# A change to a kernel

A Trainium2 kernel in Tile. Each change is traced through the code before it is run; then its result is given, and at the end why.

## The inputs

From the reference program:

~~~python
D_MODEL = 1024
BATCH = 1
SEQ = 256
DEPTH = 2
RET_HEADS = 4
RET_DK = 64
RET_DV = 128
RET_CHUNK = 128
ROPE_BASE = 10000.0
POOL_GROUPS = 4
POOL_DIM = 128
POOL_WINDOWS = (2, 4, 8, 16)
GDN_HEADS = 4
GDN_DK = 128
GDN_DV = 128
GDN_CONV = 4
GDN_CHUNK = 64
BRANCH_W = 512
N_BRANCH = 3
MOE_GROUPS = 4
MOE_EXPERTS_PER_GROUP = 4
MOE_TOP_K = 2
MOE_HIDDEN = 512
N_EXPERTS = MOE_GROUPS * MOE_EXPERTS_PER_GROUP
DEEPNORM_ALPHA = (2 * DEPTH) ** 0.25
DEEPNORM_BETA = (8 * DEPTH) ** -0.25
LN_EPS = 1e-5
RMS_EPS = 1e-6
IN_SIZES = (RET_HEADS * RET_DK, RET_HEADS * RET_DK, RET_HEADS * RET_DV, RET_HEADS * RET_DV,
            POOL_GROUPS * POOL_DIM,
            GDN_HEADS * GDN_DK, GDN_HEADS * GDN_DK, GDN_HEADS * GDN_DV, GDN_HEADS * GDN_DV,
            GDN_HEADS, GDN_HEADS,
            N_BRANCH * D_MODEL)
IN_COLS = sum(IN_SIZES)
kernel_name = "hybrid_retention_pool_gdn_hiermoe_deepnorm"
~~~

The reference program's inputs, by name, type and shape:

~~~text
x: float32 [1, 256, 1024]
w_in: float32 [2, 1024, 7176]
pool_w: float32 [2, 4, 128, 128]
pool_scale: float32 [2, 512]
conv_w: float32 [2, 4, 1536]
A_log: float32 [2, 4]
dt_bias: float32 [2, 4]
gdn_norm_w: float32 [2, 128]
w_branch: float32 [2, 3, 512, 1024]
w_out: float32 [2, 1024, 1024]
ln1_g: float32 [2, 1024]
ln1_b: float32 [2, 1024]
router_coarse_w: float32 [2, 1024, 4]
router_coarse_b: float32 [2, 4]
router_fine_w: float32 [2, 1024, 16]
router_fine_b: float32 [2, 16]
w_gate: float32 [2, 16, 1024, 512]
w_up: float32 [2, 16, 1024, 512]
w_down: float32 [2, 16, 512, 1024]
ln2_g: float32 [2, 1024]
ln2_b: float32 [2, 1024]
~~~

## The kernel

This version passes the check below. Parts that the changes do not touch are left out, as marked.

~~~python
import math
from contextlib import ExitStack
import numpy as np
import concourse.bass as bass
import concourse.tile as tile
from concourse import mybir
from concourse._compat import with_exitstack
F32 = mybir.dt.float32
F32R = mybir.dt.float32r
I32 = mybir.dt.int32
AF = mybir.ActivationFunctionType
ALU = mybir.AluOpType
AX = mybir.AxisListType
ET = mybir.EngineType
PSUM = bass.MemoryType.PSUM
P = 128
T = 256
D = 1024
DEPTH = 2
ALPHA = (2 * DEPTH) ** 0.25
LN_EPS = 1e-5
RMS_EPS = 1e-6
WINDOWS = (2, 4, 8, 16)
SLOTS = 32
NE = 16
PRE = 3
BIG = 1e30
COL = {"rqk": 0, "rv": 512, "rg": 1024, "pu": 1536, "gq": 2048, "gk": 2560, "gv": 3072, "gz": 3584,
       "ba": 4096, "gate": 4104}
CONST = {}
_at = 0
for _n, _w in (("ident", P), ("sel32", 32), ("sel4", 4), ("lt", P), ("maskd", P), ("mlev", 6 * P), ("tri", P), ("ones", P), ("iota", P),
               ("band", 4 * 256 + 4 * P), ("decay", 4 * 256), ("cos", 64), ("sin", 64), ("rank", 4), ("mhalf", 16)):
    CONST[_n] = (_at, _w)
    _at += _w
CONST_W = _at
def make_consts():
    c = np.zeros((P, CONST_W), np.float32)
    def put(name, a):
        o, w = CONST[name]
        c[:, o:o + w] = np.asarray(a, np.float64).reshape(P, w)
    j = np.arange(P)[:, None]
    i = np.arange(P)[None, :]
    causal = (j <= i) & (j // 64 == i // 64)
    put("ident", np.eye(P))
    put("lt", causal)
    put("maskd", np.where(causal, 0.0, -BIG))
    put("mlev", np.stack([(i // (2 * b) == j // (2 * b)) & ((i // b) % 2 == 1) & ((j // b) % 2 == 0)
                          for b in (1, 2, 4, 8, 16, 32)], 1))
    put("tri", j < i)
    put("ones", np.ones((P, P)))
    put("iota", np.broadcast_to(np.arange(P), (P, P)))
    t = np.arange(256)[None, :]
    band = []
    for w in WINDOWS:
        cnt = np.minimum(t + 1, w)
        band.append(((t - j >= 0) & (t - j < w)) / cnt - (t == j))
    band2 = [((i - j >= 0) & (i - j < w)) / w - (i == j) for w in WINDOWS]
    put("band", np.concatenate([np.concatenate(band, 1), np.concatenate(band2, 1)], 1))
    lg = np.log(1.0 - np.exp2(-5.0 - np.arange(4)))
    put("decay", np.stack([np.where(t >= j, np.exp(np.maximum(t - j, 0) * lg[h]), 0.0) for h in range(4)], 1) * 0.125)
    freq = (np.float32(10000.0) ** (-np.arange(32, dtype=np.float32) / np.float32(32))).astype(np.float32)
    ang = (np.arange(T, dtype=np.float32)[:, None] * freq[None, :]).astype(np.float32).astype(np.float64)
    ang = ang.reshape(2, P, 32).transpose(1, 0, 2)
    put("cos", np.cos(ang))
    put("sin", np.sin(ang))
    put("rank", np.broadcast_to(np.array([4.0, 3.0, 2.0, 1.0]), (P, 4)))
    put("mhalf", np.full((P, 16), -0.5))
    put("sel32", j % 32 == np.arange(32)[None, :])
    put("sel4", j == 32 * np.arange(4)[None, :])
    return c
@with_exitstack
def trunk(ctx: ExitStack, tc: tile.TileContext, x, w_in, pool_w, pool_scale, conv_w, A_log, dt_bias, gdn_norm_w,
          w_branch, w_out, ln1_g, ln1_b, rc_w, rc_b, rf_w, rf_b, w_gate, w_up, w_down, ln2_g, ln2_b, consts, out,
          dbg=None):
    nc = tc.nc
    dbg = dbg or {}
    cpool = ctx.enter_context(tc.tile_pool(name="cpool", bufs=1))
    pool = ctx.enter_context(tc.tile_pool(name="pool", bufs=1))
    pa = ctx.enter_context(tc.tile_pool(name="pa", bufs=4, space=PSUM))
    pt = ctx.enter_context(tc.tile_pool(name="pt", bufs=4, space=PSUM))
    uid = [0]
    def mk(shape, tag, dt=F32, bufs=1, pool_=None):
        uid[0] += 1
        return (pool_ or pool).tile(shape, dt, tag=tag, name=f"{tag}_{uid[0]}", bufs=bufs)
    def ps_a():
        return mk([P, 512], "a", bufs=4, pool_=pa)
    def ps_t():
        return mk([P, 512], "t", bufs=4, pool_=pt)
    def ps4():
        return ps_t().rearrange("p (h i) -> p h i", h=4)
    def ps2():
        return ps_t().rearrange("p (h i) -> p h i", h=2)
    def page(tag, dt=F32, bufs=1, n=1024):
        return mk([P, n], tag, dt, bufs)
    def h4(t):
        return t.rearrange("p (h i) -> p h i", h=4)
    def bh4(t):
        return t.rearrange("p (b h i) -> p b h i", b=2, h=4)
    def dump(name, ap):
        if name in dbg:
            nc.gpsimd.dma_start(dbg[name], ap)
    def small(tag, shape, dt=F32, bufs=1):
        return mk(shape, "s_" + tag, dt, bufs)
    xt = cpool.tile([P, 2, D], F32, name="xt")
    cst = cpool.tile([P, CONST_W], F32, name="cst")
    first_w = CONST["lt"][0]
    for b in range(2):
        nc.sync.dma_start(xt[:, b, :], x[0, b * P:(b + 1) * P, :])
        if b == 0:
            nc.sync.dma_start(cst[:, 0:first_w], consts[:, 0:first_w])
    def C(name):
        o, w = CONST[name]
        return cst[:, o:o + w]
    ident, lt, maskd, tri, ones = C("ident"), C("lt"), C("maskd"), C("tri"), C("ones")
    sel32, sel4 = C("sel32"), C("sel4")
    mlev = C("mlev").rearrange("p (l i) -> p l i", l=6)
    iota, rank = C("iota"), C("rank")
    band0 = C("band")[:, 0:1024].rearrange("p (g t) -> p g t", g=4)
    band1 = C("band")[:, 1024:1536].rearrange("p (g t) -> p g t", g=4)
    decay = C("decay").rearrange("p (h t) -> p h t", h=4)
    cosb = C("cos").rearrange("p (b f) -> p b f", b=2)
    sinb = C("sin").rearrange("p (b f) -> p b f", b=2)
    R = [mk([P, 2048], f"R{i}") for i in range(5)]
    Mb = [mk([P, 2048], f"M{i}") for i in range(8)]
    chan = cpool.tile([P, 104], F32, name="chan")
    def load_prep():
        nc.sync.dma_start(cst[:, first_w:], consts[:, first_w:])
        prep = page("zs", bufs=2, n=512)
        nc.sync.dma_start(prep[0:96, 0:P], conv_w.rearrange("l i (c p) -> (l i c) p", p=P))
        nc.sync.dma_start(prep[96:104, 0:P], pool_scale.rearrange("l (g p) -> (l g) p", p=P))
        pch = ps_t()
        nc.tensor.transpose(pch[:, 0:104], prep[0:104, 0:P], ident[0:104, 0:104])
        nc.vector.tensor_copy(chan, pch[:, 0:104])
    ring = list(R)
    def unit(src, cond=None):
        r = ring.pop(0)
        ring.append(r)
        view = r.rearrange("p (a b) -> p a b", a=src.shape[1])
        if cond is None:
            nc.sync.dma_start(view, src)
        else:
            nc.sync.dma_start(view, src, cond=cond)
        return view
    def rows(ap2):
        return ap2.rearrange("(p k) c -> p k c", p=P)
    def kp(ap2):
        return ap2.rearrange("(k p) c -> p k c", p=P)
    def rstd_of(src_var, n, eps, tag):
        ve = small(tag + "v", [P, n])
        nc.vector.tensor_scalar_add(ve, src_var, eps)
        r = small(tag, [P, n])
        nc.gpsimd.tensor_tensor(r, ve, C("mhalf")[:, 0:n], op=ALU.pow)
        return r
    def layer_norm(b, halves, g_bc, b_bc):
        st = small("lnst", [P, 2, 6], bufs=2)
        mv = small("lnmv", [P, 2], bufs=2)
        for c in range(2):
            nc.vector.bn_stats(st[:, c, :], halves[c])
        nc.vector.bn_aggr(mv, st)
        r = rstd_of(mv[:, 1:2], 1, LN_EPS, "lnr")
        for c in range(2):
            s = slice(512 * c, 512 * c + 512)
            nc.vector.scalar_tensor_tensor(xt[:, b, s], halves[c], mv[:, 0:1], g_bc[:, s], op0=ALU.subtract, op1=ALU.mult)
        for c in range(2):
            s = slice(512 * c, 512 * c + 512)
            nc.vector.scalar_tensor_tensor(xt[:, b, s], xt[:, b, s], r, b_bc[:, s], op0=ALU.mult, op1=ALU.add)
    def bcast(t, src, n):
        nc.gpsimd.dma_start(t[:, 0:n], src.to_broadcast([P, n]))
        return t[:, 0:n]
    def transpose_rows(src, b, evac):
        s = src.rearrange("p (c k) -> p k c", k=8)
        for q in range(2):
            p = ps4()
            for j in range(4):
                nc.tensor.transpose(p[:, j, :], s[:, 4 * q + j, :], ident)
            evac(p, slice(4 * q, 4 * q + 4), slice(b * P, (b + 1) * P))
    def split_evac(hi, lo):
        def f(p, ks, ts_):
            nc.scalar.copy(hi[:, ks, ts_], p)
            nc.vector.tensor_sub(lo[:, ks, ts_], p, hi[:, ks, ts_])
        return f
    def split_w(src):
        wh = mk([P, 1024], "wh", F32R, 3)
        wl = mk([P, 1024], "wl", F32R, 2)
        nc.scalar.copy(wh, src)
        nc.vector.tensor_sub(wl, src, wh)
        return wh, wl
    def mm3(acc, hi, lo, wh, wl, first, last):
        nc.tensor.matmul(acc, hi, wh, start=first, stop=False)
        nc.tensor.matmul(acc, lo, wh, start=False, stop=False)
        nc.tensor.matmul(acc, hi, wl, start=False, stop=last)
    def mh(t):
        return t[:, None, :].to_broadcast([P, 4, P])
    def flat(v):
        return v.rearrange("p a b -> p (a b)")
    tbs = [slice(0, P), slice(P, T)]
    for l in range(DEPTH):
# ... lines 199 to 202 left out
        def proj(c0):
            acc = [ps_a(), ps_a()]
            for hf in range(2):
                u = unit(rows(w_in[l])[:, 4 * hf:4 * hf + 4, c0:c0 + 512])
                for q in range(2):
                    wh, wl = split_w(flat(u[:, 2 * q:2 * q + 2, :]))
                    for kk in range(2):
                        k = 4 * hf + 2 * q + kk
                        s = slice(kk * 512, kk * 512 + 512)
                        for b in range(2):
                            mm3(acc[b], xh[:, k, tbs[b]], xl[:, k, tbs[b]], wh[:, s], wl[:, s], k == 0, k == 7)
            return acc
        def gdn_conv(which, ci, cv):
            acc = proj(COL[which])
            tok = page("tok", bufs=2).rearrange("p (b c) -> p b c", b=2)
            for b in range(2):
                nc.scalar.copy(tok[:, b, :], acc[b])
            if l == 0 and ci == 1:
                load_prep()
            for hp in range(2):
                p = ps2()
                for hh in range(2):
                    h = 2 * hp + hh
                    for b in range(2):
                        nc.tensor.transpose(p[:, hh, tbs[b]], tok[:, b, h * P:(h + 1) * P], ident)
                for hh in range(2):
                    h = 2 * hp + hh
                    def w(i):
                        c = l * 48 + i * 12 + ci * 4 + h
                        return chan[:, c:c + 1]
                    nc.scalar.activation(cv[:, h, :], p[:, hh, :], AF.Identity, scale=w(3))
                    for s in (1, 2, 3):
                        nc.vector.scalar_tensor_tensor(cv[:, h, s:], p[:, hh, 0:T - s], w(3 - s), cv[:, h, s:],
                                                       op0=ALU.mult, op1=ALU.add)
            nc.scalar.activation(flat(cv), flat(cv), AF.Silu)
            return cv
        K = gdn_conv("gk", 1, h4(Mb[0][:, 0:1024]))
        Q = gdn_conv("gq", 0, h4(Mb[0][:, 1024:2048]))
        V = gdn_conv("gv", 2, h4(Mb[5][:, 0:1024]))
        def sm(tag, shape=None):
            return small(tag, shape or [P, 2, 4])
        wba = sm("wba", [P, 8, 32])
        nc.vector.memset(wba, 0.0)
        nc.gpsimd.dma_start(wba[:, :, 0:8], rows(w_in[l])[:, :, COL["ba"]:COL["ba"] + 8])
        p = ps_t()
        for i in range(2):
            for xp, src in enumerate((xh, xl)):
                for j in range(4):
                    k = 4 * i + j
                    nc.tensor.matmul(p[32 * j:32 * j + 32, 0:T], wba[:, k, :], src[:, k, :].bitcast(F32),
                                     start=i == 0 and xp == 0, stop=i == 1 and xp == 1, tile_position=(0, 32 * j))
        part = page("t2", bufs=2, n=512)
        nc.scalar.copy(part[:, 0:T], p[:, 0:T])
        pba = ps_t()[:, 0:16].rearrange("p (b c) -> p b c", b=2)
        for b in range(2):
            nc.tensor.matmul(pba[:, b, :], part[:, tbs[b]], sel32[:, 0:8], start=True, stop=True)
        ea = bcast(sm("ea", [P, 4]), A_log[l:l + 1, :], 4)
        dtb = bcast(sm("dtb", [P, 4]), dt_bias[l:l + 1, :], 4)
        def bc2(t):
            return t[:, None, :].to_broadcast([P, 2, 4])
        beta, xa, nx, ex, sp, z2, g = (sm(n) for n in ("beta", "xa", "nx", "ex", "sp", "z2", "g"))
        nc.scalar.activation(ea, ea, AF.Exp)
        nc.scalar.activation(beta, pba[:, :, 0:4], AF.Exp, scale=-1.0)
# ... lines 266 to 292 left out
        for hh in range(2):
# ... lines 294 to 306 left out
        U, E = bh4(Mb[1][:, 0:1024]), bh4(Mb[1][:, 1024:2048])
# ... lines 308 to 388 left out
        WT = bh4(Mb[0][:, 0:1024])
        UU = U
# ... lines 391 to 400 left out
        GO = bh4(Mb[5][:, 0:1024])
# ... lines 402 to 442 left out
        def new_y():
            return mk([P, 4, T], "yh", F32R), mk([P, 4, T], "yl", F32R)
        def lift(r, yh, yl):
            gates = [page("tok", bufs=2) for b in range(2)]
            for half in range(2):
                acc = proj(COL["gate"] + r * 1024 + half * 512)
                for b in range(2):
                    nc.scalar.activation(gates[b][:, half * 512:half * 512 + 512], acc[b], AF.Sigmoid)
            acc = [[ps_a(), ps_a()], [ps_a(), ps_a()]]
            for hf in range(2):
                u = unit(kp(w_branch[l, r])[:, 2 * hf:2 * hf + 2, :])
                for kk in range(2):
                    k = 2 * hf + kk
                    wh, wl = split_w(u[:, kk, :])
                    for half in range(2):
                        s = slice(half * 512, half * 512 + 512)
                        for b in range(2):
                            mm3(acc[b][half], yh[:, k, tbs[b]], yl[:, k, tbs[b]], wh[:, s], wl[:, s], k == 0, k == 3)
            for b in range(2):
                first = mixed[b] is None
                if first:
                    mixed[b] = page(f"mix{b}")
                for half in range(2):
                    s = slice(half * 512, half * 512 + 512)
                    if first:
                        nc.vector.tensor_tensor(mixed[b][:, s], acc[b][half], gates[b][:, s], op=ALU.mult)
                    else:
                        nc.vector.tensor_tensor(gates[b][:, s], acc[b][half], gates[b][:, s], op=ALU.mult)
                        nc.vector.tensor_add(mixed[b][:, s], mixed[b][:, s], gates[b][:, s])
        def transpose_y(src, b, yh, yl):
            p = ps4()
            for h in range(4):
                nc.tensor.transpose(p[:, h, :], src[:, h, :], ident)
            nc.scalar.copy(yh[:, :, tbs[b]], p)
            nc.vector.tensor_sub(yl[:, :, tbs[b]], p, yh[:, :, tbs[b]])
# ... lines 478 to 502 left out
        for hh in range(2):
# ... lines 504 to 541 left out
        yh, yl = new_y()
        for q in range(2):
            p = ps2()
            for gg in range(2):
# ... lines 546 to 548 left out
                nc.tensor.matmul(p[:, gg, P:T], pu[:, 0, gs], band0[:, gi, P:T], start=True, stop=False)
                nc.tensor.matmul(p[:, gg, P:T], pu[:, 1, gs], band1[:, gi, :], start=False, stop=True)
            nc.vector.tensor_copy(pT[:, 2 * q:2 * q + 2, :], p)
            p = ps2()
            for gg in range(2):
                gi = 2 * q + gg
                nc.tensor.matmul(p[:, gg, :], pw[:, gi, :], pT[:, gi, :], start=True, stop=True)
            for gg in range(2):
                gi = 2 * q + gg
                psc = chan[:, 96 + 4 * l + gi:97 + 4 * l + gi]
                nc.scalar.activation(yh[:, gi, :], p[:, gg, :], AF.Identity, scale=psc)
                nc.vector.scalar_tensor_tensor(yl[:, gi, :], p[:, gg, :], psc, yh[:, gi, :],
                                               op0=ALU.mult, op1=ALU.subtract)
        lift(1, yh, yl)
        yh, yl = new_y()
        for b in range(2):
            transpose_y(ro[:, b], b, yh, yl)
        lift(0, yh, yl)
        acc = proj(COL["gz"])
        nwb = bcast(sm("nwb", [P, P]), gdn_norm_w[l:l + 1, :], P)
        nwz = Dm
        for b in range(2):
            nc.scalar.activation(nwz[:, b], h4(acc[b]), AF.Silu)
            nc.gpsimd.tensor_mul(nwz[:, b], nwz[:, b], mh(nwb))
            for h in range(4):
                nc.vector.scalar_tensor_tensor(GO[:, b, h, :], GO[:, b, h, :], orr[:, b, h:h + 1], nwz[:, b, h, :],
                                               op0=ALU.mult, op1=ALU.mult)
        yh, yl = new_y()
        for b in range(2):
            transpose_y(GO[:, b], b, yh, yl)
        lift(2, yh, yl)
        for b in range(2):
            dump(f"mixed{l}_{b}", mixed[b])
        mxh = mk([P, 8, T], "xh", F32R)
        mxl = mk([P, 8, T], "xl", F32R)
        for b in range(2):
            transpose_rows(mixed[b], b, split_evac(mxh, mxl))
        lng = bcast(page("tok", bufs=2), ln1_g[l:l + 1, :], D)
        lnb = bcast(page("tok", bufs=2), ln1_b[l:l + 1, :], D)
        acc = [[ps_a(), ps_a()], [ps_a(), ps_a()]]
        for u4 in range(4):
            u = unit(rows(w_out[l])[:, 2 * u4:2 * u4 + 2, :])
            ws = [split_w(u[:, kk, :]) for kk in range(2)]
            order = [(kk, b) for kk in range(2) for b in range(2)] if u4 < 3 else [(kk, b) for b in range(2) for kk in range(2)]
# ... lines 593 to 598 left out
        for b in range(2):
            for half in range(2):
                s = slice(half * 512, half * 512 + 512)
                nc.vector.scalar_tensor_tensor(xt[:, b, s], xt[:, b, s], ALPHA, acc[b][half], op0=ALU.mult, op1=ALU.add)
            layer_norm(b, [xt[:, b, 0:512], xt[:, b, 512:1024]], lng, lnb)
        dump(f"x1_{l}", xt)
        wr = small("wr", [P, 8, 32])
        nc.vector.memset(wr, 0.0)
        nc.gpsimd.dma_start(wr[:, :, 0:4], rows(rc_w[l]))
        nc.gpsimd.dma_start(wr[:, :, 4:20], rows(rf_w[l]))
        rb = small("rb", [P, 20])
        nc.gpsimd.dma_start(rb[:, 0:4], rc_b[l:l + 1, :].to_broadcast([P, 4]))
        nc.gpsimd.dma_start(rb[:, 4:20], rf_b[l:l + 1, :].to_broadcast([P, 16]))
        xT = mk([P, 8, T], "xh")
        def ev32(p, ks, ts_):
            nc.scalar.copy(xT[:, ks, ts_], p)
        for b in range(2):
            transpose_rows(xt[:, b, :], b, ev32)
        p = ps_t()
        for i in range(2):
            for j in range(4):
                k = 4 * i + j
                nc.tensor.matmul(p[32 * j:32 * j + 32, 0:T], wr[:, k, :], xT[:, k, :],
                                 start=i == 0, stop=i == 1, tile_position=(0, 32 * j))
        part = page("zs", bufs=2, n=512)
        nc.vector.tensor_copy(part[:, 0:T], p[:, 0:T])
        plg = ps_t()[:, 0:40].rearrange("p (b c) -> p b c", b=2)
        for b in range(2):
            nc.tensor.matmul(plg[:, b, :], part[:, tbs[b]], sel32[:, 0:20], start=True, stop=True)
        lg = small("lg", [P, 2, 20])
        nc.vector.tensor_tensor(lg, plg, rb[:, None, :].to_broadcast([P, 2, 20]), op=ALU.add)
        xth = [mk([P, D], "wh", F32R, 3) for b in range(2)]
        xtl = [mk([P, D], "wl", F32R, 2) for b in range(2)]
        for b in range(2):
            nc.scalar.copy(xth[b], xt[:, b, :])
            nc.gpsimd.tensor_sub(xtl[b], xt[:, b, :], xth[b])
        def first_max(eq, tag):
            v = small("fm_v", [P, 2, 4], bufs=2)
            nc.vector.tensor_tensor(v, eq, rank[:, None, :].to_broadcast([P, 2, 4]), op=ALU.mult)
            m = small("fm_m", [P, 2], bufs=2)
            nc.vector.tensor_reduce(m, v, axis=AX.X, op=ALU.max)
            o = small(tag, [P, 2, 4])
            nc.vector.tensor_tensor(o, v, m[:, :, None].to_broadcast([P, 2, 4]), op=ALU.is_equal)
            return o
        def b4(t):
            return t[:, :, None].to_broadcast([P, 2, 4])
        mx, cm, eq = small("mx", [P, 2]), small("cm", [P, 2, 4]), small("eq", [P, 2, 4])
        nc.vector.tensor_reduce(mx, lg[:, :, 0:4], axis=AX.X, op=ALU.max)
        nc.vector.tensor_sub(cm, lg[:, :, 0:4], b4(mx))
        nc.vector.tensor_single_scalar(eq, cm, 0.0, op=ALU.is_equal)
        ohg = first_max(eq, "ohg")
        fs, fsel = small("fs", [P, 2, 4, 4]), small("fsel", [P, 2, 4])
        og_b = ohg[:, :, :, None].to_broadcast([P, 2, 4, 4])
        nc.vector.tensor_tensor(fs, lg[:, :, 4:20].rearrange("p b (g e) -> p b g e", g=4), og_b, op=ALU.mult)
        nc.vector.tensor_reduce(fsel, fs.rearrange("p b g e -> p b e g"), axis=AX.X, op=ALU.add)
        mf = small("mf", [P, 2])
        nc.vector.tensor_reduce(mf, fsel, axis=AX.X, op=ALU.max)
        nc.vector.tensor_sub(fsel, fsel, b4(mf))
        nc.vector.tensor_single_scalar(eq, fsel, 0.0, op=ALU.is_equal)
        oh1 = first_max(eq, "oh1")
        f2, m2 = small("f2", [P, 2, 4]), small("m2", [P, 2])
        nc.vector.scalar_tensor_tensor(f2, oh1, -3e38, fsel, op0=ALU.mult, op1=ALU.add)
        nc.vector.tensor_reduce(m2, f2, axis=AX.X, op=ALU.max)
        nc.vector.tensor_tensor(eq, f2, b4(m2), op=ALU.is_equal)
        oh2 = first_max(eq, "oh2")
        hit = small("hit", [P, 2, 4])
        nc.vector.tensor_add(hit, oh1, oh2)
        sel = small("sel", [P, 2, 4, 4])
        nc.vector.tensor_tensor(sel, og_b, hit[:, :, None, :].to_broadcast([P, 2, 4, 4]), op=ALU.mult)
        sel = sel.rearrange("p b g e -> p b (g e)")
        pp = ps_t()[:, 0:48].rearrange("p (b c) -> p b c", b=3)
        nc.tensor.matmul(pp[:, 0, :], tri, sel[:, 0, :], start=True, stop=True)
        nc.tensor.matmul(pp[:, 1, :], ones, sel[:, 0, :], start=True, stop=False)
        nc.tensor.matmul(pp[:, 1, :], tri, sel[:, 1, :], start=False, stop=True)
        nc.tensor.matmul(pp[:, 2, :], ones, sel[:, 0, :], start=True, stop=False)
        nc.tensor.matmul(pp[:, 2, :], ones, sel[:, 1, :], start=False, stop=True)
        pos = small("pos", [P, 2, 16])
        nc.vector.scalar_tensor_tensor(pos, pp[:, 0:2, :], 1.0, sel, op0=ALU.add, op1=ALU.mult)
        nc.vector.tensor_scalar_add(pos, pos, -1.0)
        G = mk([P, 2, NE, SLOTS], "wh", F32R, 3)
        for b in range(2):
            nc.vector.tensor_tensor(G[:, b], pos[:, b, :, None].to_broadcast([P, NE, SLOTS]),
                                    iota[:, None, 0:SLOTS].to_broadcast([P, NE, SLOTS]), op=ALU.is_equal)
        cnt = small("cnt", [P, 16], I32)
        nc.vector.tensor_copy(cnt, pp[:, 2, :])
        acc = [[ps_a(), ps_a()], [ps_a(), ps_a()]]
        aid = small("aid", [P, P])
        nc.gpsimd.tensor_scalar_mul(aid, ident, ALPHA)
        for b in range(2):
            for half in range(2):
                nc.tensor.matmul(acc[b][half], aid, xt[:, b, half * 512:half * 512 + 512], start=True, stop=False)
        xg = [mk([P, 4, NE * SLOTS], "xl"), mk([P, 4, NE * SLOTS], "xh")]
        for k in range(8):
            p = ps_t()
# ... lines 693 to 698 left out
            else:
                nc.vector.tensor_copy(xg[k // 4][:, k % 4, :], p)
        ce, pg = small("ce", [P, 2, 4]), small("pg", [P, 2])
        e2, w1 = small("e2", [P, 2]), small("w1", [P, 2])
        nc.scalar.activation(ce, cm, AF.Exp)
        nc.scalar.activation(e2, m2, AF.Exp)
# ... lines 705 to 709 left out
        nc.vector.tensor_mul(e2, e2, w1)
        we = small("we", [P, 2, 4])
        nc.vector.tensor_tensor(we, oh1, b4(w1), op=ALU.mult)
        nc.vector.tensor_tensor(oh2, oh2, b4(e2), op=ALU.mult)
        nc.vector.tensor_add(we, we, oh2)
        comb = small("comb", [P, 2, 4, 4])
        nc.vector.tensor_tensor(comb, og_b, we[:, :, None, :].to_broadcast([P, 2, 4, 4]), op=ALU.mult)
        comb = comb.rearrange("p b g e -> p b (g e)")
        dump(f"comb{l}", comb)
        gwT = page("tok", bufs=2).rearrange("p (q t) -> p q t", q=4)
        Gw = []
        for b in range(2):
            t = page("t2", bufs=2, n=512)
            nc.gpsimd.tensor_tensor(t.rearrange("p (e s) -> p e s", e=NE), G[:, b].bitcast(F32),
                                    comb[:, b, :, None].to_broadcast([P, NE, SLOTS]), op=ALU.mult)
            Gw.append(t)
        for q in range(4):
            p = ps_t()
            for b in range(2):
                nc.tensor.transpose(p[:, tbs[b]], Gw[b][:, q * P:(q + 1) * P], ident)
            nc.scalar.copy(gwT[:, q, :], p[:, 0:T])
        def scatter(gT, y, last=False):
            for b in range(2):
                for half in range(2):
                    nc.tensor.matmul(acc[b][half], gT[:, tbs[b]], y[:, half * 512:half * 512 + 512], start=False, stop=last)
        def overflow(e, base, wg, wu, wd, split):
            gg = page("t2", bufs=2, n=512).rearrange("p (w b s) -> p w b s", w=2, b=2)
            for b in range(2):
                nc.vector.tensor_scalar(gg[:, 0, b, :], iota, float(base), pos[:, b, e:e + 1], op0=ALU.add, op1=ALU.is_equal)
                nc.vector.tensor_scalar_mul(gg[:, 1, b, :], gg[:, 0, b, :], comb[:, b, e:e + 1])
            if split:
                xo = [mk([P, 8, P], "yh", F32R), mk([P, 8, P], "yl", F32R)]
            else:
                xo = [mk([P, 8, P], "yh")]
            for q in range(2):
                p = ps4()
                for j in range(4):
                    for b in range(2):
                        nc.tensor.matmul(p[:, j, :], xt[:, b, :].rearrange("p (c k) -> p k c", k=8)[:, 4 * q + j, :],
                                         gg[:, 0, b, :], start=b == 0, stop=b == 1)
                nc.scalar.copy(xo[0][:, 4 * q:4 * q + 4, :], p)
                if split:
                    nc.vector.tensor_sub(xo[1][:, 4 * q:4 * q + 4, :], p, xo[0][:, 4 * q:4 * q + 4, :])
            pr = ps_t(), ps_t()
            for p, w in zip(pr, (wg, wu)):
                for hf in range(2):
                    for q in range(2):
                        if split:
                            wh, wl = split_w(flat(w[hf][:, 2 * q:2 * q + 2, :]))
                        for kk in range(2):
                            k = 4 * hf + 2 * q + kk
                            s = slice(kk * 512, kk * 512 + 512)
                            if split:
                                mm3(p, xo[0][:, k, :], xo[1][:, k, :], wh[:, s], wl[:, s], k == 0, k == 7)
                            else:
                                nc.tensor.matmul(p, xo[0][:, k, :], w[hf][:, 2 * q + kk, :], start=k == 0, stop=k == 7)
            goT = page("t2", bufs=2, n=512)
            p = ps_t()
            for b in range(2):
                nc.tensor.transpose(p[:, tbs[b]], gg[:, 1, b, :], ident)
            nc.scalar.copy(goT[:, 0:T], p[:, 0:T])
            ho = page("zs", bufs=2, n=512)
            nc.scalar.activation(ho, pr[0], AF.Silu)
            nc.vector.tensor_mul(ho, ho, pr[1])
            p = ps4()
            for k in range(4):
                nc.tensor.transpose(p[:, k, :], ho[:, k * P:(k + 1) * P], ident)
            if split:
                hoT = [mk([P, 4, P], "zs", F32R, 2), mk([P, 4, P], "t2", F32R, 2)]
                nc.scalar.copy(hoT[0], p)
                nc.vector.tensor_sub(hoT[1], p, hoT[0])
            else:
                hoT = [h4(page("zs", bufs=2, n=512))]
                nc.scalar.copy(hoT[0], p)
            yo = mk([P, D], "yh")
            py = ps_t(), ps_t()
            for k in range(4):
                wk = wd[k // 2][:, k % 2, :]
                if split:
                    wh, wl = split_w(wk)
                for half in range(2):
                    s = slice(half * 512, half * 512 + 512)
                    if split:
                        mm3(py[half], hoT[0][:, k, :], hoT[1][:, k, :], wh[:, s], wl[:, s], k == 0, k == 3)
                    else:
                        nc.tensor.matmul(py[half], hoT[0][:, k, :], wk[:, s], start=k == 0, stop=k == 3)
            nc.scalar.copy(yo[:, 0:512], py[0])
            nc.vector.tensor_copy(yo[:, 512:1024], py[1])
            scatter(goT, yo)
        ring[:] = [Mb[i] for i in (0, 1, 2, 3, 4, 7, 6, 5)] + ring
        state = {}
        def gate_up(e):
            cond = None
            if e >= PRE:
                cond = nc.sync.value_load(cnt[0:1, e:e + 1], min_val=0, max_val=T) > 0
            wg = [unit(rows(w_gate[l, e])[:, 4 * i:4 * i + 4, :], cond) for i in range(2)]
            wu = [unit(rows(w_up[l, e])[:, 4 * i:4 * i + 4, :], cond) for i in range(2)]
            wd = [unit(kp(w_down[l, e])[:, 2 * i:2 * i + 2, :], cond) for i in range(2)]
            es = slice(e * SLOTS, (e + 1) * SLOTS)
            p = ps_t()
            for k in range(8):
                for j, w in enumerate((wg, wg, wu, wu)):
                    c = (j % 2) * 256
                    nc.tensor.matmul(p[32 * j:32 * j + 32, 0:256], xg[k // 4][:, k % 4, es],
                                     w[k // 4][:, k % 4, c:c + 256], start=k == 0, stop=k == 7, tile_position=(0, 32 * j))
            hh = page("ul", bufs=2, n=512)
            nc.scalar.activation(hh[64:128, 0:256], p[0:64, 0:256], AF.Silu)
            nc.vector.tensor_mul(hh[64:128, 256:512], hh[64:128, 0:256], p[64:128, 0:256])
            state[e] = (wg, wu, wd, hh)
        ybuf = [None]
        def down(e):
            wg, wu, wd, hh = state.pop(e)
            p = ps_t()[:, 0:128].rearrange("p (c s) -> p c s", c=2)
            for c in range(2):
                nc.tensor.transpose(p[:, c, :], hh[64:128, 256 + c * P:256 + (c + 1) * P], ident[64:128, 64:128])
            hT = small("hT", [P, 2, 2, SLOTS], bufs=2)
            nc.vector.tensor_copy(hT, p.rearrange("p c (f s) -> p f c s", f=2))
            p = ps_t()
            for k in range(4):
                for j in range(4):
                    nc.tensor.matmul(p[32 * j:32 * j + 32, 0:256], hT[:, k // 2, k % 2, :],
                                     wd[k // 2][:, k % 2, 256 * j:256 * j + 256], start=k == 0, stop=k == 3,
                                     tile_position=(0, 32 * j))
            if e % 4 == 0:
                ybuf[0] = page(f"mix{e // 4 % 2}")
            y = ybuf[0]
            ys = slice(32 * (e % 4), 32 * (e % 4) + 32)
            for j in range(4):
                f = nc.scalar.copy if j % 2 else nc.vector.tensor_copy
                f(y[ys, 256 * j:256 * j + 256], p[32 * j:32 * j + 32, 0:256])
            n = nc.values_load(cnt[0:1, e:e + 1], engines=[ET.PE, ET.DVE, ET.Activation], min_val=0, max_val=T)
            with tc.If(n > SLOTS + P):
                overflow(e, SLOTS + P, wg, wu, wd, False)
            with tc.If(n > SLOTS):
                overflow(e, SLOTS, wg, wu, wd, True)
            if e % 4 == 3:
                scatter(gwT[:, e // 4, :], y, e == NE - 1)
        for e in range(NE + 1):
            if e < NE:
                gate_up(e)
            if e > 0:
                down(e - 1)
        ring[:] = [r for r in ring if any(r is x_ for x_ in R)]
        lng = bcast(page("tok", bufs=2), ln2_g[l:l + 1, :], D)
        lnb = bcast(page("mix0"), ln2_b[l:l + 1, :], D)
        for b in range(2):
            layer_norm(b, acc[b], lng, lnb)
        dump(f"x2_{l}", xt)
    for b in range(2):
        nc.sync.dma_start(out[0, b * P:(b + 1) * P, :], xt[:, b, :])
_INS = ["x", "w_in", "pool_w", "pool_scale", "conv_w", "A_log", "dt_bias", "gdn_norm_w", "w_branch", "w_out",
        "ln1_g", "ln1_b", "router_coarse_w", "router_coarse_b", "router_fine_w", "router_fine_b",
        "w_gate", "w_up", "w_down", "ln2_g", "ln2_b"]
_OUTS = [((1, T, D), "float32")]
def kernel(**inputs):
# ... lines 865 to 869 left out
    for name in _INS + ["consts"]:
        a = np.ascontiguousarray(inputs[name])
        arrays[f"in_{name}_dram"] = a
        args.append(nc.dram_tensor(f"in_{name}_dram", a.shape, mybir.dt.from_np(a.dtype), kind="ExternalInput").ap())
    for i, (shape, dtype) in enumerate(_OUTS):
        dt = mybir.dt.from_np(np.dtype(dtype))
        args.append(nc.dram_tensor(f"out_{i}_dram", shape, dt, kind="ExternalOutput").ap())
# ... lines 877 to 881 left out
~~~

## The check

Each version is built for the chip and then run in the instruction-level simulator with its race detector on. The run must end, and the outputs must be finite and agree with the reference within bounds. A version can fail by a data race, a semaphore race, a deadlock, NaN or inf, wrong values, a read of memory that it has not written, or a refusal by the build. The simulator fills memory that was never written with NaN and refuses most reads of bytes that still belong to an earlier tile. Tile gives a tile its slot at its first write; tiles of one tag take their slots in the order in which the code first writes them, while other ready work may be reordered; a deadlock over slots is found when the kernel is built. The race detector takes semaphore waits and drains, with what follows from them, as order. Queue order serves between TensorE's matmuls and transposes, except in the row-tile case below; on another engine it does not order a compute instruction's write after an earlier compute instruction's read, whatever the distance. It also counts as data races, when nothing orders them, two engines on one PSUM bank and 32-partition quadrant, reads included; two matmuls from different row tiles of one tiling mode into one bank and quadrant; and two Pool instructions in which different Q7 cores both read or both write the same 16 partitions, the cores being counted from each operand's start partition. A wait on an engine's compute instruction covers its earlier compute instructions. Most reads of SBUF or PSUM bytes last written under another tensor's name are refused, padding included.

## Change 1, to the kernel above

~~~diff
--- before.py
+++ after.py
@@ -27,13 +27,22 @@
 BIG = 1e30
 COL = {"rqk": 0, "rv": 512, "rg": 1024, "pu": 1536, "gq": 2048, "gk": 2560, "gv": 3072, "gz": 3584,
        "ba": 4096, "gate": 4104}
+GROUPS = (0, 2, 3, 1)
 CONST = {}
-_at = 0
-for _n, _w in (("ident", P), ("sel32", 32), ("sel4", 4), ("lt", P), ("maskd", P), ("mlev", 6 * P), ("tri", P), ("ones", P), ("iota", P),
-               ("band", 4 * 256 + 4 * P), ("decay", 4 * 256), ("cos", 64), ("sin", 64), ("rank", 4), ("mhalf", 16)):
-    CONST[_n] = (_at, _w)
-    _at += _w
-CONST_W = _at
+CONST_W = 0
+for _n, _w in (("ident", P), ("sel32", 32), ("sel4", 4), ("tri", P), ("ones", P), ("iota", P), ("rank", 4),
+               ("rankg", 4), ("mhalf", 16)):
+    CONST[_n] = (CONST_W, _w)
+    CONST_W += _w
+FIRST_W = CONST["tri"][0]
+DENSE_0 = CONST_W
+for _n, _w in (("lt", P), ("maskd", P), ("mlev", 6 * P), ("decay", 4 * 256)):
+    CONST[_n] = (CONST_W, _w)
+    CONST_W += _w
+DENSE_1 = CONST_W
+for _n, _w in (("band", 4 * 256 + 4 * P), ("cos", 64), ("sin", 64)):
+    CONST[_n] = (CONST_W, _w)
+    CONST_W += _w
 def make_consts():
     c = np.zeros((P, CONST_W), np.float32)
     def put(name, a):
@@ -65,6 +74,7 @@
     put("cos", np.cos(ang))
     put("sin", np.sin(ang))
     put("rank", np.broadcast_to(np.array([4.0, 3.0, 2.0, 1.0]), (P, 4)))
+    put("rankg", np.broadcast_to(4.0 - np.array(GROUPS), (P, 4)))
     put("mhalf", np.full((P, 16), -0.5))
     put("sel32", j % 32 == np.arange(32)[None, :])
     put("sel4", j == 32 * np.arange(4)[None, :])
@@ -103,29 +113,32 @@
     def small(tag, shape, dt=F32, bufs=1):
         return mk(shape, "s_" + tag, dt, bufs)
     xt = cpool.tile([P, 2, D], F32, name="xt")
-    cst = cpool.tile([P, CONST_W], F32, name="cst")
-    first_w = CONST["lt"][0]
+    cst = cpool.tile([P, DENSE_0], F32, name="cst")
     for b in range(2):
         nc.sync.dma_start(xt[:, b, :], x[0, b * P:(b + 1) * P, :])
         if b == 0:
-            nc.sync.dma_start(cst[:, 0:first_w], consts[:, 0:first_w])
+            nc.sync.dma_start(cst[:, 0:FIRST_W], consts[:, 0:FIRST_W])
+    R = [mk([P, 2048], f"R{i}") for i in range(5)]
+    Mb = [mk([P, 2048], f"M{i}") for i in range(10)]
     def C(name):
         o, w = CONST[name]
-        return cst[:, o:o + w]
+        if o < DENSE_0:
+            return cst[:, o:o + w]
+        if o < DENSE_1:
+            return Mb[8][:, o - DENSE_0:o - DENSE_0 + w]
+        return Mb[9][:, o - DENSE_1:o - DENSE_1 + w]
     ident, lt, maskd, tri, ones = C("ident"), C("lt"), C("maskd"), C("tri"), C("ones")
     sel32, sel4 = C("sel32"), C("sel4")
     mlev = C("mlev").rearrange("p (l i) -> p l i", l=6)
-    iota, rank = C("iota"), C("rank")
+    iota = C("iota")
     band0 = C("band")[:, 0:1024].rearrange("p (g t) -> p g t", g=4)
     band1 = C("band")[:, 1024:1536].rearrange("p (g t) -> p g t", g=4)
     decay = C("decay").rearrange("p (h t) -> p h t", h=4)
     cosb = C("cos").rearrange("p (b f) -> p b f", b=2)
     sinb = C("sin").rearrange("p (b f) -> p b f", b=2)
-    R = [mk([P, 2048], f"R{i}") for i in range(5)]
-    Mb = [mk([P, 2048], f"M{i}") for i in range(8)]
     chan = cpool.tile([P, 104], F32, name="chan")
     def load_prep():
-        nc.sync.dma_start(cst[:, first_w:], consts[:, first_w:])
+        nc.sync.dma_start(cst[:, FIRST_W:], consts[:, FIRST_W:DENSE_0])
         prep = page("zs", bufs=2, n=512)
         nc.sync.dma_start(prep[0:96, 0:P], conv_w.rearrange("l i (c p) -> (l i c) p", p=P))
         nc.sync.dma_start(prep[96:104, 0:P], pool_scale.rearrange("l (g p) -> (l g) p", p=P))
@@ -219,6 +232,9 @@
                 nc.scalar.copy(tok[:, b, :], acc[b])
             if l == 0 and ci == 1:
                 load_prep()
+            if ci == 2:
+                nc.sync.dma_start(Mb[8][:, 0:DENSE_1 - DENSE_0], consts[:, DENSE_0:DENSE_1])
+                nc.sync.dma_start(Mb[9][:, 0:CONST_W - DENSE_1], consts[:, DENSE_1:CONST_W])
             for hp in range(2):
                 p = ps2()
                 for hh in range(2):
@@ -241,7 +257,7 @@
         V = gdn_conv("gv", 2, h4(Mb[5][:, 0:1024]))
         def sm(tag, shape=None):
             return small(tag, shape or [P, 2, 4])
-        wba = sm("wba", [P, 8, 32])
+        wba = sm("wsm", [P, 8, 32])
         nc.vector.memset(wba, 0.0)
         nc.gpsimd.dma_start(wba[:, :, 0:8], rows(w_in[l])[:, :, COL["ba"]:COL["ba"] + 8])
         p = ps_t()
@@ -565,7 +581,7 @@
             transpose_y(ro[:, b], b, yh, yl)
         lift(0, yh, yl)
         acc = proj(COL["gz"])
-        nwb = bcast(sm("nwb", [P, P]), gdn_norm_w[l:l + 1, :], P)
+        nwb = bcast(sm("row", [P, P]), gdn_norm_w[l:l + 1, :], P)
         nwz = Dm
         for b in range(2):
             nc.scalar.activation(nwz[:, b], h4(acc[b]), AF.Silu)
@@ -602,13 +618,15 @@
                 nc.vector.scalar_tensor_tensor(xt[:, b, s], xt[:, b, s], ALPHA, acc[b][half], op0=ALU.mult, op1=ALU.add)
             layer_norm(b, [xt[:, b, 0:512], xt[:, b, 512:1024]], lng, lnb)
         dump(f"x1_{l}", xt)
-        wr = small("wr", [P, 8, 32])
+        wr = small("wsm", [P, 8, 32])
         nc.vector.memset(wr, 0.0)
-        nc.gpsimd.dma_start(wr[:, :, 0:4], rows(rc_w[l]))
-        nc.gpsimd.dma_start(wr[:, :, 4:20], rows(rf_w[l]))
         rb = small("rb", [P, 20])
-        nc.gpsimd.dma_start(rb[:, 0:4], rc_b[l:l + 1, :].to_broadcast([P, 4]))
-        nc.gpsimd.dma_start(rb[:, 4:20], rf_b[l:l + 1, :].to_broadcast([P, 16]))
+        for at, g, n in ((0, 0, 1), (1, 2, 2), (3, 1, 1)):
+            nc.gpsimd.dma_start(wr[:, :, at:at + n], rows(rc_w[l])[:, :, g:g + n])
+            nc.gpsimd.dma_start(wr[:, :, 4 + 4 * at:4 + 4 * (at + n)], rows(rf_w[l])[:, :, 4 * g:4 * (g + n)])
+            nc.gpsimd.dma_start(rb[:, at:at + n], rc_b[l:l + 1, g:g + n].to_broadcast([P, n]))
+            nc.gpsimd.dma_start(rb[:, 4 + 4 * at:4 + 4 * (at + n)],
+                                rf_b[l:l + 1, 4 * g:4 * (g + n)].to_broadcast([P, 4 * n]))
         xT = mk([P, 8, T], "xh")
         def ev32(p, ks, ts_):
             nc.scalar.copy(xT[:, ks, ts_], p)
@@ -632,7 +650,7 @@
         for b in range(2):
             nc.scalar.copy(xth[b], xt[:, b, :])
             nc.gpsimd.tensor_sub(xtl[b], xt[:, b, :], xth[b])
-        def first_max(eq, tag):
+        def first_max(eq, tag, rank):
             v = small("fm_v", [P, 2, 4], bufs=2)
             nc.vector.tensor_tensor(v, eq, rank[:, None, :].to_broadcast([P, 2, 4]), op=ALU.mult)
             m = small("fm_m", [P, 2], bufs=2)
@@ -646,7 +664,7 @@
         nc.vector.tensor_reduce(mx, lg[:, :, 0:4], axis=AX.X, op=ALU.max)
         nc.vector.tensor_sub(cm, lg[:, :, 0:4], b4(mx))
         nc.vector.tensor_single_scalar(eq, cm, 0.0, op=ALU.is_equal)
-        ohg = first_max(eq, "ohg")
+        ohg = first_max(eq, "ohg", C("rankg"))
         fs, fsel = small("fs", [P, 2, 4, 4]), small("fsel", [P, 2, 4])
         og_b = ohg[:, :, :, None].to_broadcast([P, 2, 4, 4])
         nc.vector.tensor_tensor(fs, lg[:, :, 4:20].rearrange("p b (g e) -> p b g e", g=4), og_b, op=ALU.mult)
@@ -655,17 +673,18 @@
         nc.vector.tensor_reduce(mf, fsel, axis=AX.X, op=ALU.max)
         nc.vector.tensor_sub(fsel, fsel, b4(mf))
         nc.vector.tensor_single_scalar(eq, fsel, 0.0, op=ALU.is_equal)
-        oh1 = first_max(eq, "oh1")
+        oh1 = first_max(eq, "oh1", C("rank"))
         f2, m2 = small("f2", [P, 2, 4]), small("m2", [P, 2])
         nc.vector.scalar_tensor_tensor(f2, oh1, -3e38, fsel, op0=ALU.mult, op1=ALU.add)
         nc.vector.tensor_reduce(m2, f2, axis=AX.X, op=ALU.max)
         nc.vector.tensor_tensor(eq, f2, b4(m2), op=ALU.is_equal)
-        oh2 = first_max(eq, "oh2")
+        oh2 = first_max(eq, "oh2", C("rank"))
         hit = small("hit", [P, 2, 4])
         nc.vector.tensor_add(hit, oh1, oh2)
         sel = small("sel", [P, 2, 4, 4])
-        nc.vector.tensor_tensor(sel, og_b, hit[:, :, None, :].to_broadcast([P, 2, 4, 4]), op=ALU.mult)
-        sel = sel.rearrange("p b g e -> p b (g e)")
+        og_r = ohg[:, :, None, :].to_broadcast([P, 2, 4, 4])
+        nc.vector.tensor_tensor(sel, og_r, hit[:, :, :, None].to_broadcast([P, 2, 4, 4]), op=ALU.mult)
+        sel = sel.rearrange("p b e g -> p b (e g)")
         pp = ps_t()[:, 0:48].rearrange("p (b c) -> p b c", b=3)
         nc.tensor.matmul(pp[:, 0, :], tri, sel[:, 0, :], start=True, stop=True)
         nc.tensor.matmul(pp[:, 1, :], ones, sel[:, 0, :], start=True, stop=False)
@@ -682,7 +701,7 @@
         cnt = small("cnt", [P, 16], I32)
         nc.vector.tensor_copy(cnt, pp[:, 2, :])
         acc = [[ps_a(), ps_a()], [ps_a(), ps_a()]]
-        aid = small("aid", [P, P])
+        aid = small("row", [P, P])
         nc.gpsimd.tensor_scalar_mul(aid, ident, ALPHA)
         for b in range(2):
             for half in range(2):
@@ -713,8 +732,8 @@
         nc.vector.tensor_tensor(oh2, oh2, b4(e2), op=ALU.mult)
         nc.vector.tensor_add(we, we, oh2)
         comb = small("comb", [P, 2, 4, 4])
-        nc.vector.tensor_tensor(comb, og_b, we[:, :, None, :].to_broadcast([P, 2, 4, 4]), op=ALU.mult)
-        comb = comb.rearrange("p b g e -> p b (g e)")
+        nc.vector.tensor_tensor(comb, og_r, we[:, :, :, None].to_broadcast([P, 2, 4, 4]), op=ALU.mult)
+        comb = comb.rearrange("p b e g -> p b (e g)")
         dump(f"comb{l}", comb)
         gwT = page("tok", bufs=2).rearrange("p (q t) -> p q t", q=4)
         Gw = []
@@ -732,11 +751,13 @@
             for b in range(2):
                 for half in range(2):
                     nc.tensor.matmul(acc[b][half], gT[:, tbs[b]], y[:, half * 512:half * 512 + 512], start=False, stop=last)
-        def overflow(e, base, wg, wu, wd, split):
+        def picks(e, base):
             gg = page("t2", bufs=2, n=512).rearrange("p (w b s) -> p w b s", w=2, b=2)
             for b in range(2):
                 nc.vector.tensor_scalar(gg[:, 0, b, :], iota, float(base), pos[:, b, e:e + 1], op0=ALU.add, op1=ALU.is_equal)
                 nc.vector.tensor_scalar_mul(gg[:, 1, b, :], gg[:, 0, b, :], comb[:, b, e:e + 1])
+            return gg
+        def overflow(gg, wg, wu, wd, split):
             if split:
                 xo = [mk([P, 8, P], "yh", F32R), mk([P, 8, P], "yl", F32R)]
             else:
@@ -763,7 +784,7 @@
                                 mm3(p, xo[0][:, k, :], xo[1][:, k, :], wh[:, s], wl[:, s], k == 0, k == 7)
                             else:
                                 nc.tensor.matmul(p, xo[0][:, k, :], w[hf][:, 2 * q + kk, :], start=k == 0, stop=k == 7)
-            goT = page("t2", bufs=2, n=512)
+            goT = mk([P, T], "yl")
             p = ps_t()
             for b in range(2):
                 nc.tensor.transpose(p[:, tbs[b]], gg[:, 1, b, :], ident)
@@ -775,7 +796,7 @@
             for k in range(4):
                 nc.tensor.transpose(p[:, k, :], ho[:, k * P:(k + 1) * P], ident)
             if split:
-                hoT = [mk([P, 4, P], "zs", F32R, 2), mk([P, 4, P], "t2", F32R, 2)]
+                hoT = [mk([P, 4, P], "zs", F32R, 2), mk([P, 4, P], "ul", F32R, 2)]
                 nc.scalar.copy(hoT[0], p)
                 nc.vector.tensor_sub(hoT[1], p, hoT[0])
             else:
@@ -796,15 +817,16 @@
             nc.scalar.copy(yo[:, 0:512], py[0])
             nc.vector.tensor_copy(yo[:, 512:1024], py[1])
             scatter(goT, yo)
-        ring[:] = [Mb[i] for i in (0, 1, 2, 3, 4, 7, 6, 5)] + ring
+        ring[:] = [Mb[i] for i in (0, 1, 2, 3, 4, 8, 7, 9, 6, 5)] + ring
         state = {}
         def gate_up(e):
             cond = None
             if e >= PRE:
                 cond = nc.sync.value_load(cnt[0:1, e:e + 1], min_val=0, max_val=T) > 0
-            wg = [unit(rows(w_gate[l, e])[:, 4 * i:4 * i + 4, :], cond) for i in range(2)]
-            wu = [unit(rows(w_up[l, e])[:, 4 * i:4 * i + 4, :], cond) for i in range(2)]
-            wd = [unit(kp(w_down[l, e])[:, 2 * i:2 * i + 2, :], cond) for i in range(2)]
+            we_ = GROUPS[e % 4] * 4 + e // 4
+            wg = [unit(rows(w_gate[l, we_])[:, 4 * i:4 * i + 4, :], cond) for i in range(2)]
+            wu = [unit(rows(w_up[l, we_])[:, 4 * i:4 * i + 4, :], cond) for i in range(2)]
+            wd = [unit(kp(w_down[l, we_])[:, 2 * i:2 * i + 2, :], cond) for i in range(2)]
             es = slice(e * SLOTS, (e + 1) * SLOTS)
             p = ps_t()
             for k in range(8):
@@ -815,10 +837,10 @@
             hh = page("ul", bufs=2, n=512)
             nc.scalar.activation(hh[64:128, 0:256], p[0:64, 0:256], AF.Silu)
             nc.vector.tensor_mul(hh[64:128, 256:512], hh[64:128, 0:256], p[64:128, 0:256])
-            state[e] = (wg, wu, wd, hh)
+            state[e] = (wg, wu, wd, hh, picks(e, SLOTS))
         ybuf = [None]
         def down(e):
-            wg, wu, wd, hh = state.pop(e)
+            wg, wu, wd, hh, gg = state.pop(e)
             p = ps_t()[:, 0:128].rearrange("p (c s) -> p c s", c=2)
             for c in range(2):
                 nc.tensor.transpose(p[:, c, :], hh[64:128, 256 + c * P:256 + (c + 1) * P], ident[64:128, 64:128])
@@ -839,9 +861,9 @@
                 f(y[ys, 256 * j:256 * j + 256], p[32 * j:32 * j + 32, 0:256])
             n = nc.values_load(cnt[0:1, e:e + 1], engines=[ET.PE, ET.DVE, ET.Activation], min_val=0, max_val=T)
             with tc.If(n > SLOTS + P):
-                overflow(e, SLOTS + P, wg, wu, wd, False)
+                overflow(picks(e, SLOTS + P), wg, wu, wd, False)
             with tc.If(n > SLOTS):
-                overflow(e, SLOTS, wg, wu, wd, True)
+                overflow(gg, wg, wu, wd, True)
             if e % 4 == 3:
                 scatter(gwT[:, e // 4, :], y, e == NE - 1)
         for e in range(NE + 1):
~~~

### Trace

1. Hunks in order.
- `CONST` is split three ways: `cst` keeps 572 columns (`DENSE_0`); `lt, maskd, mlev, decay` (2048 columns) move to `Mb[8]`; `band, cos, sin` (1664) move to `Mb[9]`. `GROUPS` and `rankg` are new.
- `cst` shrinks, `Mb` grows to 10 tiles, `C` redirects.
- `load_prep` loads `cst[:, 164:572]`.
- `gdn_conv` with `ci == 2` loads `Mb[8]` and `Mb[9]` in every layer.
- `wba` and `wr` share tag `s_wsm`; `nwb` and `aid` share `s_row`.
- Router weights and biases load in permuted group order.
- `first_max` takes its rank as an argument.
- `sel` and `comb` become `(e g)` ordered.
- `picks` is split out of `overflow`; `goT` moves to tag `yl`; `hoT[1]` moves to tag `ul`.
- `ring` gains `Mb[8]` and `Mb[9]`; `gate_up` maps `we_` and calls `picks(e, SLOTS)`.
- `down` calls `picks(e, SLOTS + P)` inside the first `tc.If` and hands `gg` to the second.

2. Constants. `FIRST_W` = 128+32+4 = 164. `DENSE_0` = 164+384+4+4+16 = 572. Block one is 128+128+768+1024 = 2048 columns and fills `Mb[8]` exactly. Block two is 1536+128 = 1664 ≤ 2048. `rank`, `rankg`, `mhalf`, `tri` and `iota` arrive in `load_prep`, which runs in the first `gdn_conv` of layer 0. Are the `Mb[8]`/`Mb[9]` constants read before `ci == 2`? The body of `gdn_conv` reads only `ident` and `chan`. The reload `nc.sync.dma_start(Mb[8]...)` runs again in layer 1, after the ring has overwritten these tiles with expert weights. The readers of `lt`, `mlev` and `decay` lie in left-out lines after `V`; lines 199 to 202 are also left out.

3. Space. `cst` drops from 4280 to 572 columns, 14832 bytes less per partition. Two `Mb` tiles add 16384. `s_wsm` saves 1024 and `s_row` saves 512. Net change: +16 bytes before padding. The full total cannot be formed from the printed lines.

4. Shared small tags. `wba` is last read by the `ba` matmuls, and `wr` is memset much later. `nwb` is last read by `gpsimd.tensor_mul` before `lift(2)`, and `aid` is written in the router section. Each old tile is finished in program order before the new tile's first write.

5. Router loads. The trips (0,0,1), (1,2,2), (3,1,1) put groups 0,2,3,1 in positions 0..3, which matches `GROUPS`. Fine columns: 4:8 take 0:4, 8:16 take 8:16, 16:20 take 4:8. All 20 columns of `rb` are written. `rankg` = 4,2,1,3 favours the lowest original group on a tie. The coarse loads now include one-column slices of `rc_w`, which are element-wise DMAs of 1024 descriptors. The Trainium skill page "DMA: Bandwidth & Descriptors" says a non-contiguous last dimension lowers to a descriptor per element and advises against it. Whether the builder refuses such a load is not settled by the printed lines, so this stays a possible refusal.

6. Expert index. The flat index is e = fine·4 + position. `we_ = GROUPS[e % 4] * 4 + e // 4` gives e=0→0, e=1→8, e=7→1·4+1=5, e=15→7. `sel` and `comb` share the `(e g)` order, so `pos`, `cnt`, `G` and `gwT` agree with the weights.

7. Ring. It holds 15 tiles and each expert takes six units. Expert 0 takes entries 0–5, expert 1 takes 6–11, expert 2 takes 12–14 and 0–2. `gate_up(2)` is traced after `down(0)`, so entries 0–2 are free. Units skipped by `cond` for e ≥ 3 reuse entries 3 onward, all written by then. The unwritten tail `Mb[9][:, 1664:2048]` is filled by entry 7, an unconditional load of expert 1.

8. Tag `t2` has `bufs=2`. The loop order is `gate_up(0)`, `gate_up(1)`, `down(0)`, `gate_up(2)`, and so on.
- `gate_up(0)`: `picks(0, 32)` writes `gg0` and takes a `t2` slot, freed after the `Gw` transposes.
- `gate_up(1)`: `picks(1, 32)` writes `gg1` and takes the other slot.
- `down(0)`, first block `tc.If(n > SLOTS + P)`: `picks(0, 160)` calls `page("t2", bufs=2, n=512)`, a third tile.

Is a slot free at that point? `gg0` is last read in `overflow(gg, wg, wu, wd, True)`, the second block of `down(0)`, by the `xo` matmuls and the `goT` transposes. `gg1` is last read in the second block of `down(1)`. Both readers come after the first block in program order.

9. Can the order be bent? Tiles of one tag are first written in code order, so `gg0` and `gg1` take their slots before the third tile, and `gg1` cannot be delayed. The third tile therefore needs `gg0` released, which needs the second block to run first. Both blocks end in `scatter(goT, yo)`, accumulating into `acc[b][half]`, so the second block's writes depend on the first block's writes of the same PSUM tiles. Both also allocate `xo` and `yo` under `yh`, and `goT` under `yl`, each with one slot; the first block's tiles are written first by the same tag rule. An `If` block is scheduled as one unit. The cycle is: the first block waits for a `t2` slot, the slot waits for the second block, the second block waits for the first. It does not depend on `cnt`, because slots are assigned at build.

10. Tag `ul` has `bufs=2`. At `down(e)` the tiles `hh(e)` and `hh(e+1)` are live. `hh(e)` is last read by the transposes at the top of `down(e)`, before the blocks, so `hoT[1]` gets that slot. `hh(e+2)` follows after the `mm3` reads. Two slots suffice.

11. Tag `yl` has one slot. In the split case `xo[1]` is last read by the gate/up `mm3` loop, which precedes the copy into `goT`. In the unsplit case only `goT` uses the tag. `[P, T]` fp32 is 1 KiB, within the 4 KiB slot, and `scatter` reads `gT[:, tbs[b]]` inside 0:256. Tag `zs` keeps `ho` and `hoT[0]`, two tiles in two slots.

12. Weighing. Constants, shared tags, expert mapping, ring, `ul` and `yl` close on the lines quoted. Two refusals are only possible: the one-column DMA, and space that was already near the limit. The `t2` cycle of steps 8 and 9 is certain on every schedule and arises in layer 0 at `down(0)`. The build is expected to report a deadlock over slots.

Verdict before the run: it deadlocks (chance of passing: 6 in 100).

### Result

The version deadlocked.

~~~text
DeadlockException: Deadlock detected!
Tile s_row_1848_10485 (needed by I-10486, InstTensorScalarPtr from kernel.py::705) is waiting for a slot of tag 's_row' of pool 'pool' (bufs=1); all of that tag's slots are held by s_row_1731_9912.
Tile s_wsm_1806_10362 (needed by I-10363, InstMemset from kernel.py::622) is waiting for a slot of tag 's_wsm' of pool 'pool' (bufs=1); all of that tag's slots are held by s_wsm_1469_8427.
Tile t2_476_2708 (needed by I-2707, BassTileConditionalBlock from kernel.py::863) is waiting for a slot of tag 't2' of pool 'pool' (bufs=2); all of that tag's slots are held by t2_468_2616, t2_471_2663.
If the tiles on a line above must be live at the same time, raise bufs= for their tag or give some of them another tag.
  line 899, in kernel: with tile.TileContext(nc) as tc:
~~~

## Trying a fix

Steps 8 and 9: conditional block I-2707 at kernel.py::863 wants t2_476_2708, while t2_468_2616 and t2_471_2663 (`gg0`, `gg1`) hold both slots. The `s_row` and `s_wsm` lines are likely layer-1 work queued behind it. The first block's `picks` needs another tag.

~~~diff
--- before.py
+++ after.py
@@ -752,6 +752,6 @@
                 for half in range(2):
                     nc.tensor.matmul(acc[b][half], gT[:, tbs[b]], y[:, half * 512:half * 512 + 512], start=False, stop=last)
-        def picks(e, base):
-            gg = page("t2", bufs=2, n=512).rearrange("p (w b s) -> p w b s", w=2, b=2)
+        def picks(e, base, tag="t2"):
+            gg = page(tag, bufs=2, n=512).rearrange("p (w b s) -> p w b s", w=2, b=2)
             for b in range(2):
                 nc.vector.tensor_scalar(gg[:, 0, b, :], iota, float(base), pos[:, b, e:e + 1], op0=ALU.add, op1=ALU.is_equal)
@@ -862,5 +862,5 @@
             n = nc.values_load(cnt[0:1, e:e + 1], engines=[ET.PE, ET.DVE, ET.Activation], min_val=0, max_val=T)
             with tc.If(n > SLOTS + P):
-                overflow(picks(e, SLOTS + P), wg, wu, wd, False)
+                overflow(picks(e, SLOTS + P, "wl"), wg, wu, wd, False)
             with tc.If(n > SLOTS):
                 overflow(gg, wg, wu, wd, True)
~~~

Tag `wl` has two 4 KiB slots. The unsplit block uses neither, and the split block already took both in the passing kernel, so they are free by `down(0)`. The new tile dies inside the first block, and `t2` then holds only `gg(e)` and `gg(e+1)`. No space is added. Remaining risk: the change's own 16 bytes, the new `ul` and `yl` sharing, and left-out readers of the moved constants. Chance of passing: 85 in 100.

The patched version passed the check.

The pass confirms that moving the first block's `gg` to `wl` ends the wait over `t2`; the patched version was not run on a chip. The patch cures the fault for the check. It gives up no part of the change, only a `wl` slot while the first block holds its `gg`. The readers of `xtl`, which also uses `wl`, are left out, but a slot that it never freed would have ended the build in a deadlock. The `ul` and `yl` moves passed, but no run tested them alone.

## Why change 1 failed

Tiles of one tag that must be live together cannot outnumber its `bufs`; the message states this in its closing advice. The two early `gg` tiles fill the tag, and the one that must go first is released only by a block behind the block that asks for a third.

In the original kernel `gg` was allocated inside each block, so no `t2` tile lived from one block into the next.

On a chip. The build stops while the instructions are being ordered, so no program exists and nothing reaches a chip.

The trace in hindsight. Steps 8 and 9 decided it, and both hold.

Step 2 rested on left-out lines for the readers of `Mb[8]`, and for those of `Mb[9]` other than the printed matmuls on `band0` and `band1`. Step 12 therefore claimed too much in saying that the constants "close on the lines quoted". Its "space that was already near the limit" was a guess, as step 3 formed no total. The patched version keeps the one-column router loads, the same `cst` and `Mb` tiles, the shared `s_wsm` and `s_row` tags and the `ul` and `yl` moves. Its pass settles, for this check, the doubts of steps 2, 3 and 5 and agrees with steps 4, 10 and 11.

To carry over. When a tile's allocation is hoisted into an earlier stage of a software-pipelined loop, count the tiles of its tag live at each later allocation, those inside `tc.If` blocks included, against `bufs`. Check whether the reader that frees a slot comes after the block that needs it.
